# Trunk layer: gated recurrence, windowed attention, pooling, output projection, layer norm

A Trainium2 kernel in raw Bass, and a series of changes to it. Each change is traced through the code, then its result is given.

The kernel works through 2048 positions in four blocks of 512, and every engine runs its own loop over the blocks. In a block the tensor engine issues 26 input units (`project`) and 8 output units (`project_out`), and forms each product in them by three matmuls over operands split into a high and a low part. The scalar engine evacuates the input units' PSUM banks and makes the high parts of inputs and weights, while the vector engine makes their low parts and does most of the elementwise work. The smaller steps of attention, pooling and recurrence are placed by `schedule` in the middle of a unit or after it, and the tensor, scalar and vector engines follow the same table. Counting semaphores with a fixed number of increments per block order the engines, and the sync queue loads weights and inputs and stores the rows.

## The inputs

The reference program's inputs, by name, type and shape:

~~~text
x: float32 [1, 2048, 1024]
w_in: float32 [1, 1024, 3328]
b_in: float32 [1, 3328]
lb_logits: float32 [1, 512]
a_norm_gain: float32 [1, 512]
pool_w: float32 [1, 4, 64, 64]
pool_scale: float32 [1, 256]
attn_sinks: float32 [1, 4]
w_out: float32 [1, 1024, 1024]
b_out: float32 [1, 1024]
ln_gain: float32 [1, 1024]
ln_bias: float32 [1, 1024]
~~~

## The kernel

This version passes the check below. Parts that the changes do not touch are left out, as marked.

~~~python
from contextlib import ExitStack
import numpy as np
import concourse.bass as bass
from concourse import mybir
F32 = mybir.dt.float32
F32R = mybir.dt.float32r
I32 = mybir.dt.int32
ALU = mybir.AluOpType
ACT = mybir.ActivationFunctionType
AX = mybir.AxisListType
P = 128
D = 1024
SEQ = 2048
TB = 512
BLOCKS = SEQ // TB
KT = D // P
A_HEADS, B_TILES, KV = 4, 2, 2
HD = 64
EPS = 1e-5
F_FLOOR = 1e-6
NEG = -1e30
ALPHA = 2.0 ** 0.25
SCALE = HD ** -0.5
EXP_CAP = 2.0 ** 60
POOL_WINDOWS = (2, 4, 8, 16)
PAD = 16
CHUNK = 128
CHUNKS = TB // CHUNK
PAIRS = TB // P
LEVELS = (8, 16, 32, 64)
IN_UNITS = 26
OUT_UNITS = 8
UNITS = IN_UNITS + OUT_UNITS
XP = KT // 2
ROWS = TB // P
U_CQ, U_CK, U_CV, U_B = 0, 2, 3, 4
U_HEAD = (6, 10, 14, 18)
U_LOGITS = 5
U_GATE = (9, 13, 17, 21, 22, 23, 24, 25)
CHAINS = tuple(sorted(U_GATE + U_HEAD + tuple(u + 1 for u in U_HEAD)))
M_C, M_B, M_A = 0, 2, 4
PR_BIN, PR_LB, PR_GAIN, PR_PSC, PR_SINK = 0, 26, 30, 34, 36
PR_N = 40
K_ID, K_MEAN, K_R16, K_R128, K_PEN, K_CORR, K_WINV, K_MASK = 0, 128, 256, 768, 1280, 1408, 1440, 1442
K_N = K_MASK + 128 + 4 * 64
# ... lines 46 to 51 left out
    def heads(base, g):
        return np.concatenate([base + (j * 2 + g) * HD + np.arange(HD) for j in range(KV)])
# ... lines 54 to 61 left out
def mixing_order():
    tiles = [2 * 256 + 256 + np.concatenate([(j * 2 + g) * HD + np.arange(HD) for j in range(KV)]) for g in range(2)]
    tiles += [512 + t * P + np.arange(P) for t in range(B_TILES)]
    return tiles + [h * P + np.arange(P) for h in range(A_HEADS)]
# ... lines 66 to 84 left out
def schedule():
    table = [([], []) for _ in range(UNITS)]
    MID, AFTER = 0, 1
    def put(n, half, *step):
        table[n][half].append(step)
    for h, u in enumerate(U_HEAD):
        for c in range(CHUNKS):
            put(u + 5 + c, MID, "chunk_out", h, c)
            put(u + 4 + c, MID if c else AFTER, "chunk_scores", h, c)
        put(u + 8, AFTER, "norm", h)
    put(4, AFTER, "v_turn", 0)
    put(5, MID, "v_turn", 1)
    for p in range(PAIRS):
        put(7 + p, AFTER, "attend", p)
    for p in range(PAIRS):
        put(U_LOGITS + 1 + p, MID, "normalise", p)
        put(U_LOGITS + 2 + p, MID, "p_turn", p)
    for p in range(PAIRS):
        put(U_LOGITS + p, AFTER, "logits", p)
    for t in range(B_TILES):
        put(6 + t, AFTER, "windows", t)
        put(8 + t, MID, "pool_mix", t)
    for c, u in enumerate(CHAINS):
        put(u + 1, MID, "sigmoid", c)
        put(u + (2 if u in (U_GATE[0], U_GATE[-1]) else 1), MID, "use_sigmoid", c)
    for h, u in enumerate(U_HEAD):
        put(u + 1, AFTER, "log_decay", h)
        put(u + 2, MID, "differences", h)
        put(u + 2, AFTER, "exponentials", h)
        put(u + 3, MID, "products", h)
    for s in range(ROWS):
        put(25 + s, AFTER, "residual", s)
    put(IN_UNITS + 3, AFTER, "take_rows", 0)
    return table
def unit_bank(n):
    return n if n < 4 else n % 2
def w_slot(u):
    u %= UNITS
    return 1 if u == UNITS - 1 else u % 3
HEAD_PIECES = [("w", 0), ("w", 1), ("w", 2)]
SPLITS = [[("w", n + 3)] for n in range(IN_UNITS)]
SPLITS += [[("x", XP + j), ("w", IN_UNITS + 3 + j)] for j in range(XP)]
SPLITS += [[], [("w", 33)], [("w", 34)], [("w", 35), ("w", 36)]]
BODY_PIECES = [p for after in SPLITS for p in after]
AHEAD_LOADS = 2
PER = {
# ... lines 131 to 143 left out
AHEAD = ("y_taken", "out_landed")
def trunk_kernel(nc, xt, xr, w, params, consts, pool_w, b_out, ln_gain, ln_bias, out):
    S_TABLE = schedule()
    with ExitStack() as ctx:
        def sb(name, shape, dt=F32):
            return ctx.enter_context(nc.sbuf_tensor(name, shape, dt))
        def bank(n):
            return ctx.enter_context(nc.psum_tensor(f"bank{n}", [P, 512], F32))
        sem = {name: ctx.enter_context(nc.semaphore(name)) for name in PER}
        raw_in = [ctx.enter_context(nc.semaphore(f"raw_in{i}")) for i in range(2)]
        first_x_in = [ctx.enter_context(nc.semaphore(f"first_x_in{j}")) for j in range(XP)]
        params_in = ctx.enter_context(nc.semaphore("params_in"))
        consts_in = ctx.enter_context(nc.semaphore("consts_in"))
        rest_in = ctx.enter_context(nc.semaphore("rest_in"))
        dve_ready = ctx.enter_context(nc.semaphore("dve_setup"))
        act_ready = ctx.enter_context(nc.semaphore("act_setup"))
        dve_step = ctx.enter_context(nc.semaphore("dve_step"))
        act_step = ctx.enter_context(nc.semaphore("act_step"))
# ... lines 162 to 218 left out
        def nth(b, name, n):
            return b * PER[name] + (n + (PER[name] if name in AHEAD else 0))
        def nth_before(b, name, n):
            return b * PER[name] + n
        def used_event(n):
            if n in U_GATE:
                return "mix_ready", U_GATE.index(n) + 1
            return "sig_used", 1 + [u for u in CHAINS if u not in U_GATE].index(n)
        block = ctx.enter_context(nc.Block())
        @block.sync
        def _(sp):
            pieces = HEAD_PIECES + BODY_PIECES + BODY_PIECES[:AHEAD_LOADS]
            def load(b, i):
                kind, n = pieces[i]
                if i >= 2:
                    k2, n2 = pieces[i - 2]
                    if b is None:
                        sp.wait_ge(sem[f"{k2}_lo"], n2 + 1)
                    else:
                        if i - 2 >= len(HEAD_PIECES) + len(BODY_PIECES):
                            n2 += PER[f"{k2}_lo"]
                        sp.wait_ge(sem[f"{k2}_lo"], nth(b, f"{k2}_lo", n2 + 1))
                src = w[n % UNITS] if kind == "w" else xt[b + 1, n - XP]
                sp.dma_start(raw[i % 2][:], src).then_inc(raw_in[i % 2], 16)
            load(None, 0)
            for j in range(XP):
                sp.dma_start(mixed[:, 2 * j:2 * j + 2, :], xt[0, j].rearrange("p (a t) -> p a t", a=2)).then_inc(first_x_in[j], 16)
            load(None, 1)
            sp.dma_start(par[:], params).then_inc(params_in, 16)
            load(None, 2)
            sp.dma_start(kc[:], consts).then_inc(consts_in, 16)
            for i in range(len(HEAD_PIECES), len(HEAD_PIECES) + AHEAD_LOADS):
                load(None, i)
            with sp.Fori(0, BLOCKS) as b:
                for i in range(len(HEAD_PIECES) + AHEAD_LOADS, len(pieces)):
                    load(b, i)
                    if pieces[i] == ("w", 26):
                        sp.wait_ge(sem["chunk_done"], nth(b, "chunk_done", 12))
                        sp.wait_ge(sem["out_landed"], nth_before(b, "out_landed", 16 * ROWS))
                    if pieces[i] in (("w", 26), ("w", 27)):
                        for s in range(2 * pieces[i][1] - 52, 2 * pieces[i][1] - 50):
                            sp.dma_start(rows[:, s, :], xr[b, s]).then_inc(sem["x_in"], 16)
                for i in range(2):
                    sp.wait_ge(sem["pool_row"], nth(b, "pool_row", i + 1))
                    sp.dma_start(out[b, i], rows[:, i, :]).then_inc(sem["out_landed"], 16)
                    sp.wait_ge(sem["dve_row"], nth(b, "dve_row", i + 1))
                    sp.dma_start(out[b, 2 + i], rows[:, 2 + i, :]).then_inc(sem["out_landed"], 16)
            sp.wait_ge(sem["out_landed"], PER["out_landed"] * (BLOCKS + 1))
            total = len(HEAD_PIECES) + AHEAD_LOADS + BLOCKS * len(BODY_PIECES)
            for i in range(2):
                sp.wait_ge(raw_in[i], 16 * ((total + 1 - i) // 2))
        @block.gpsimd
        def _(pool):
            pool.sem_inc(sem["out_landed"], PER["out_landed"])
            pool.wait_ge(rest_in, 16 * 7)
            with pool.Fori(0, BLOCKS) as b:
                for s in range(2):
                    pool.wait_ge(sem["scaled"], nth(b, "scaled", s + 1))
                    nc.gpsimd.tensor_tensor(rows[:, s, :], rows[:, s, :], beta[:], ALU.add).then_inc(sem["pool_row"], 1)
        @block.tensor
        def _(pe):
            def project(b, n, mid):
# ... lines 281 to 283 left out
                if n < 4:
                    pe.wait_ge(sem["y_taken"], nth_before(b, "y_taken", n + 1))
                else:
                    pe.wait_ge(sem["proj_taken"], nth(b, "proj_taken", n - 3 if n < 6 else n - 1))
                for kt in range(KT):
                    if n == 0 and kt % 2 == 0:
                        pe.wait_ge(sem["x_lo"], nth(b, "x_lo", kt // 2 + 1))
                    if kt == KT // 2:
                        mid()
                    if kt == KT - 1 and 0 < n - U_LOGITS < PAIRS:
                        pe.wait_ge(sem["p_exp"], nth(b, "p_exp", n - U_LOGITS))
                    c = slice(kt * P, kt * P + P)
                    for step, (wx, xx) in enumerate(((w_hi, xt_hi), (w_hi, xt_lo), (w_lo, xt_hi))):
                        mm = nc.tensor.matmul(o[:], wx[ws][:, c], xx[:, kt, :],
                                              start=(kt == 0 and step == 0), stop=(kt == KT - 1 and step == 2))
                mm.then_inc(sem["unit_done"], 1)
            def project_out(b, n, mid):
                half, kp = divmod(n - IN_UNITS, 4)
# ... lines 302 to 304 left out
                if half == 1 and kp == 0:
                    pe.wait_ge(sem["o_taken"], nth(b, "o_taken", 16))
                    pe.wait_ge(sem["state_ready"], nth(b, "state_ready", 16))
                    pe.wait_ge(sem["mean_taken"], nth(b, "mean_taken", A_HEADS))
                    pe.wait_ge(sem["p_exp"], nth(b, "p_exp", PAIRS))
                for j in range(2):
                    if j == 1:
                        mid()
                    for s in range(ROWS):
                        if n == IN_UNITS and j == 0:
                            if s < 2:
                                pe.wait_ge(sem["proj_taken"], nth(b, "proj_taken", IN_UNITS - 1 + s))
                            elif s == 2:
                                pe.wait_ge(sem["scores_taken"], nth(b, "scores_taken", 16))
                            else:
                                pe.wait_ge(sem["turn_taken"], nth(b, "turn_taken", 16))
                        for step, (mx, wx) in enumerate(((mix_hi, w_hi), (mix_hi, w_lo), (mix_lo, w_hi))):
                            mm = nc.tensor.matmul(banks[4 * half + s][:], mx[:, 2 * kp + j, s * P:s * P + P],
                                                  wx[ws][:, j * 512:j * 512 + 512],
                                                  start=(kp == 0 and j == 0 and step == 0),
                                                  stop=(kp == 3 and j == 1 and step == 2))
                mm.then_inc(sem["unit_done"], 1)
            def v_turn(b, e):
                if e == 0:
                    pe.wait_ge(sem["proj_taken"], nth(b, "proj_taken", U_CV + 1))
                    pe.wait_ge(dve_ready, 2)
                    pe.wait_ge(consts_in, 16)
                    pe.wait_ge(sem["y_taken"], nth_before(b, "y_taken", 2 * ROWS))
                for p in range(PAIRS):
                    mm = nc.tensor.transpose(banks[2 + e][:, p * P:p * P + P], vt_[:, p * P + e * HD:p * P + e * HD + P], ident)
                mm.then_inc(sem["v_turned"], 1)
            def logits(b, p):
                for j in range(KV):
                    r = slice(j * HD, j * HD + HD)
                    for e in range(2):
                        at = p * P + e * HD
                        for g in range(2):
                            mm = nc.tensor.matmul(banks[6 + j][e * HD:e * HD + HD, g * P:g * P + P],
                                                  qt[g][r, at:at + HD], kt_[r, at:at + P], start=True, stop=True)
                mm.then_inc(sem["logits_done"], 1)
            def p_turn(b, p):
                pe.wait_ge(sem["p_ready"], nth(b, "p_ready", p + 1))
                if p:
                    pe.wait_ge(sem["pt_taken"], nth(b, "pt_taken", p))
                for h in range(4):
                    mm = nc.tensor.transpose(banks[4][:, h * P:h * P + P], prob[p % 2][:, h * P:h * P + P], ident)
                mm.then_inc(sem["p_turned"], 1)
            def attend(b, p):
                pe.wait_ge(sem["pt_taken"], nth(b, "pt_taken", p + 1))
                if p == 0:
                    pe.wait_ge(sem["v_taken"], nth(b, "v_taken", 2))
                else:
                    pe.wait_ge(sem["attend_taken"], nth(b, "attend_taken", p))
                pv = pt.rearrange("k (j g e t) -> k j g e t", j=2, g=2, e=2)
                ov = banks[5][:, 0:2 * P].rearrange("d (g e t) -> d g e t", g=2, e=2)
                for j in range(KV):
                    r = slice(j * HD, j * HD + HD)
                    for e in range(2):
                        mm = nc.tensor.matmul(ov[r, :, e, :], v_win[e][:, p * P + j * HD:p * P + j * HD + HD],
                                              pv[:, j, :, e, :], start=True, stop=True)
                mm.then_inc(sem["attend_done"], 1)
            def pool_mix(b, t):
                pe.wait_ge(rest_in, 16 * 7)
                pe.wait_ge(sem["pooled"], nth(b, "pooled", t + 1))
                pe.wait_ge(sem["v_taken"], nth(b, "v_taken", t + 1))
                nc.tensor.matmul(banks[2 + t][:], pw[:, t, :], pooled[t][:], start=True, stop=True).then_inc(sem["pool_done"], 1)
            def chunk_scores(b, h, c):
                i = h * CHUNKS + c
                hb = heads[h % 2]
                t = slice(c * CHUNK, c * CHUNK + CHUNK)
                if c == 0:
                    pe.wait_ge(sem["prep_done"], nth(b, "prep_done", h + 1))
                    pe.wait_ge(sem["proj_taken"], nth(b, "proj_taken", U_HEAD[h] + 3))
                if i == 0:
                    pe.wait_ge(sem["pool_taken"], nth(b, "pool_taken", B_TILES))
# ... lines 380 to 390 left out
            def chunk_out(b, h, c):
# ... lines 392 to 403 left out
                nc.tensor.matmul(banks[4][:, 0:P], vn, sct[i % 2][:], start=True, stop=False)
                nc.tensor.matmul(banks[4][:, 0:P], state[:, h, :], hb[:, N_QIN, t], start=False, stop=True).then_inc(sem["chunk_done"], 1)
            def norm(b, h):
                pe.wait_ge(sem["o_taken"], nth(b, "o_taken", h * CHUNKS + CHUNKS))
                if h:
                    pe.wait_ge(sem["mean_taken"], nth(b, "mean_taken", h))
                nc.tensor.matmul(banks[6][:], mean_w, osq[h % 2][:], start=True, stop=True).then_inc(sem["mean_done"], 1)
            steps = {"v_turn": v_turn, "logits": logits, "p_turn": p_turn, "attend": attend, "pool_mix": pool_mix,
                     "chunk_scores": chunk_scores, "chunk_out": chunk_out, "norm": norm}
            def run(b, todo):
                for name, *at in todo:
                    if name in steps:
                        steps[name](b, *at)
            with pe.Fori(0, BLOCKS) as b:
                for n in range(UNITS):
                    (project if n < IN_UNITS else project_out)(b, n, lambda: run(b, S_TABLE[n][0]))
                    run(b, S_TABLE[n][1])
        @block.scalar
        def _(act):
            own = [0]
            def counted():
                own[0] += 1
                return 1
            act.preload_act_table_set("natural_log_exp_and_others")
            def high_x(j, src):
                j %= XP
                nc.scalar.activation(xt_hi[:, 2 * j:2 * j + 2, :], src, ACT.Copy).then_inc(sem["x_hi"], 1)
            def high_w(u, src):
                nc.scalar.activation(w_hi[w_slot(u)][:], src[:], ACT.Copy).then_inc(sem["w_hi"], 1)
            landed_count = [0, 0]
            def split_high(b, i, kind, n):
                landed_count[i % 2] += 1
                if b is None:
                    act.wait_ge(raw_in[i % 2], 16 * landed_count[i % 2])
                else:
                    act.wait_ge(raw_in[i % 2], b * (8 * len(BODY_PIECES)) + 16 * landed_count[i % 2])
                if kind == "x":
                    high_x(n, raw[i % 2][:].rearrange("p (a t) -> p a t", a=2))
                else:
                    high_w(n, raw[i % 2])
            split_high(None, 0, *HEAD_PIECES[0])
            for j in range(XP):
                act.wait_ge(first_x_in[j], 16)
                high_x(j, mixed[:, 2 * j:2 * j + 2, :])
            for i in (1, 2):
                split_high(None, i, *HEAD_PIECES[i])
            act.wait_ge(dve_ready, 1)
            for g in range(4):
                r = slice((g % 2) * HD, (g % 2) * HD + HD)
                act.dma_start(pw[r, g // 2, r], pool_w[g]).then_inc(rest_in, 16)
            for dst, src in ((bout, b_out), (gain, ln_gain), (beta, ln_bias)):
                act.dma_start(dst[:], src.partition_broadcast(P)).then_inc(rest_in, 16)
            nc.scalar.activation(lb_tmp[:, 1, :], lb_tmp[:, 0, :], ACT.Exp).then_inc(act_ready, 1)
            act.wait_ge(dve_ready, 2)
            act.wait_ge(params_in, 16)
            def bias(n):
                return par[:, PR_BIN + n:PR_BIN + n + 1]
            def take_unit(b, n):
                src = banks[unit_bank(n)][:]
                if n in CHAINS:
                    c = CHAINS.index(n)
                    if c >= 2:
                        name, count = used_event(CHAINS[c - 2])
                        act.wait_ge(sem[name], nth(b, name, count))
                    if n not in U_HEAD:
                        nc.scalar.activation(lin[c % 2][:], src, ACT.Identity, bias=bias(n))
                    nc.scalar.activation(sig[c % 2][:], src, ACT.Exp, bias=nbin[:, n:n + 1], scale=-1.0).then_inc(sem["proj_taken"], 1)
                    return
                if n < U_CK:
                    dst = qt[n - U_CQ]
                elif n == U_CK:
                    dst = kt_[:, HD:HD + TB]
                elif n == U_CV:
                    dst = vt_[:, HD:HD + TB]
                elif n < U_HEAD[0]:
                    dst = ub[:, n - U_B, PAD:PAD + TB]
                else:
                    h = U_HEAD.index(n - 2)
                    dst = heads[h % 2][:, N_V, :]
                    if h == 1:
                        act.wait_ge(sem["attend_done"], nth(b, "attend_done", PAIRS))
                    elif h >= 2:
                        act.wait_ge(sem["chunk_done"], nth(b, "chunk_done", 4 * (h - 1)))
                nc.scalar.activation(dst, src, ACT.Identity, bias=bias(n)).then_inc(sem["proj_taken"], 1)
            def sigmoid(b, c):
                act.wait_ge(sem["d_ready"], nth(b, "d_ready", c + 1))
                nc.scalar.activation(sig[c % 2][:], sig[c % 2][:], ACT.Ln).then_inc(act_step, counted())
                act.wait_ge(act_step, own[0])
                nc.scalar.activation(sig[c % 2][:], sig[c % 2][:], ACT.Exp, scale=-1.0).then_inc(sem["sig_ready"], 1)
            def v_turn(b, e):
                act.wait_ge(sem["v_turned"], nth(b, "v_turned", e + 1))
                nc.scalar.activation(v_win[e], banks[2 + e][:], ACT.Copy).then_inc(sem["v_taken"], 1)
            def logits(b, p):
                act.wait_ge(sem["max_ready"], nth(b, "max_ready", p + 1))
                for h in range(4):
                    j, g = divmod(h, 2)
                    nc.scalar.activation(prob[p % 2][:, h * P:h * P + P], banks[6 + j][:, g * P:g * P + P], ACT.Exp,
                                         bias=nm[:, p % 2, h:h + 1], scale=SCALE, accum_out=den[:, p % 2, h:h + 1])
                ins = nc.scalar.activation(es[:, p % 2, :], es[:, p % 2, :], ACT.Exp)
                ins.then_inc(sem["p_exp"], 1)
            def p_turn(b, p):
                act.wait_ge(sem["p_turned"], nth(b, "p_turned", p + 1))
                if p:
                    act.wait_ge(sem["attend_done"], nth(b, "attend_done", p))
                nc.scalar.activation(pt, banks[4][:], ACT.Copy).then_inc(sem["pt_taken"], 1)
# ... lines 509 to 516 left out
            def pool_mix(b, t):
                act.wait_ge(sem["pool_done"], nth(b, "pool_done", t + 1))
                nc.scalar.activation(mixed[:, M_B + t, :], banks[2 + t][:], ACT.Copy,
                                     scale=par[:, PR_PSC + t:PR_PSC + t + 1]).then_inc(sem["pool_taken"], 1)
            def log_decay(b, h):
                act.wait_ge(sem["floored"], nth(b, "floored", h + 1))
                nc.scalar.activation(logf[:], logf[:], ACT.Ln).then_inc(sem["logf_ready"], 1)
# ... lines 524 to 538 left out
            def chunk_scores(b, h, c):
                i = h * CHUNKS + c
                act.wait_ge(sem["turned"], nth(b, "turned", i + 1))
                if i >= 2:
                    act.wait_ge(sem["chunk_done"], nth(b, "chunk_done", i - 1))
                nc.scalar.activation(kv_nat[i % 2][:], banks[3][:, 0:2 * P], ACT.Copy).then_inc(sem["turn_taken"], 1)
# ... lines 545 to 553 left out
            def norm(b, h):
                act.wait_ge(sem["mean_done"], nth(b, "mean_done", h + 1))
                nc.scalar.activation(osq[h % 2][:], banks[6][:], ACT.Ln, bias=eps[:]).then_inc(sem["mean_taken"], 1)
                act.wait_ge(sem["mean_taken"], nth(b, "mean_taken", h + 1))
                nc.scalar.activation(osq[h % 2][:], osq[h % 2][:], ACT.Exp, scale=-0.5).then_inc(sem["inv_ready"], 1)
            steps = {"v_turn": v_turn, "logits": logits, "p_turn": p_turn, "attend": attend, "pool_mix": pool_mix, "sigmoid": sigmoid,
                     "log_decay": log_decay, "exponentials": exponentials, "chunk_scores": chunk_scores, "chunk_out": chunk_out, "norm": norm}
            def run(b, todo):
                for name, *at in todo:
                    if name in steps:
                        steps[name](b, *at)
            with act.Fori(0, BLOCKS) as b:
                i = len(HEAD_PIECES)
                for n in range(UNITS):
                    run(b, S_TABLE[n][0])
                    act.wait_ge(sem["unit_done"], nth(b, "unit_done", n + 1))
                    if n < IN_UNITS:
                        take_unit(b, n)
                    for piece in SPLITS[n]:
                        split_high(b, i, *piece)
                        i += 1
                    run(b, S_TABLE[n][1])
                for half in range(2):
                    two = slice(2 * half, 2 * half + 2)
                    act.wait_ge(sem["var_ready"], nth(b, "var_ready", half + 1))
                    nc.scalar.activation(rstd[:, two], mv[:, two, 1], ACT.Ln, bias=eps[:]).then_inc(act_step, counted())
                    act.wait_ge(act_step, own[0])
                    nc.scalar.activation(rstd[:, two], rstd[:, two], ACT.Exp, scale=-0.5).then_inc(sem["rstd_ready"], 1)
                    if half == 0:
                        act.wait_ge(sem["nmr_ready"], nth(b, "nmr_ready", 1))
                        for s in range(2):
                            nc.scalar.activation(rows[:, s, :], rows[:, s, :], ACT.Identity, bias=nmr[:, s:s + 1],
                                                 scale=rstd[:, s:s + 1]).then_inc(sem["normed"], 1)
                act.sem_clear(act_step)
                own[0] = 0
        @block.vector
        def _(dve):
            own = [0]
            def counted():
                own[0] += 1
                return 1
            dve.sem_inc(sem["y_taken"], PER["y_taken"])
            for buf in (pw, state, sct[0], sct[1], kt_, vt_, ub):
                nc.vector.memset(buf[:], 0.0).then_inc(dve_step, counted())
            nc.vector.memset(eps[:], EPS).then_inc(dve_step, counted())
            def split_low(b, i, kind, n):
                if b is None:
                    dve.wait_ge(sem[f"{kind}_hi"], n + 1)
                else:
                    dve.wait_ge(sem[f"{kind}_hi"], nth(b, f"{kind}_hi", n + 1))
                if kind == "w":
                    nc.vector.tensor_tensor(w_lo[w_slot(n)][:], raw[i % 2][:], w_hi[w_slot(n)][:].bitcast(F32), ALU.subtract).then_inc(sem["w_lo"], 1)
                else:
                    low_x(n % XP, raw[i % 2][:].rearrange("p (a t) -> p a t", a=2))
            def low_x(j, src):
                pair = slice(2 * j, 2 * j + 2)
                nc.vector.tensor_tensor(xt_lo[:, pair, :], src, xt_hi[:, pair, :].bitcast(F32), ALU.subtract).then_inc(sem["x_lo"], 1)
            split_low(None, 0, *HEAD_PIECES[0])
            for j in range(XP):
                dve.wait_ge(sem["x_hi"], j + 1)
                low_x(j, mixed[:, 2 * j:2 * j + 2, :])
            split_low(None, 1, *HEAD_PIECES[1])
            dve.wait_ge(params_in, 16)
            dve.wait_ge(dve_step, own[0])
            logit = par[:, PR_LB:PR_LB + A_HEADS]
            nc.vector.tensor_tensor(lb_tmp[:, 0, :], logit, logit, ALU.subtract).then_inc(dve_ready, 1)
            split_low(None, 2, *HEAD_PIECES[2])
            nc.vector.tensor_scalar(nbin[:], par[:, PR_BIN:PR_BIN + IN_UNITS], -1.0, None, ALU.mult).then_inc(dve_step, counted())
            nc.vector.tensor_scalar(nsink[:], par[:, PR_SINK:PR_SINK + 4], -1.0, None, ALU.mult).then_inc(dve_step, counted())
            dve.wait_ge(act_ready, 1)
            nc.vector.reciprocal(lb_tmp[:, 2, :], lb_tmp[:, 1, :]).then_inc(dve_step, counted())
            dve.wait_ge(dve_step, own[0])
            nc.vector.tensor_tensor(lb_tmp[:, 2, :], lb_tmp[:, 1, :], lb_tmp[:, 2, :], ALU.mult).then_inc(dve_step, counted())
            dve.wait_ge(dve_step, own[0])
            nc.vector.tensor_tensor(lb[:], lb_tmp[:, 2, :], lb_tmp[:, 2, :], ALU.subtract).then_inc(dve_step, counted())
# ... lines 629 to 635 left out
            def start_sigmoid(b, c):
                dve.wait_ge(sem["proj_taken"], nth(b, "proj_taken", CHAINS[c] + 1))
                nc.vector.tensor_scalar(sig[c % 2][:], sig[c % 2][:], EXP_CAP, 1.0, ALU.min, ALU.add).then_inc(sem["d_ready"], 1)
# ... lines 639 to 664 left out
            def windows(b, t):
# ... lines 666 to 669 left out
                u = ub[:, t, :]
                nc.vector.tensor_tensor(a[:, 1:n], u[:, 1:n], u[:, 0:n - 1], ALU.add).then_inc(dve_step, counted())
                dve.wait_ge(dve_step, own[0])
                r = hi_ if t == 0 else slice(0, P)
                nc.vector.tensor_tensor(c[r, 3:n], a[r, 3:n], a[r, 1:n - 2], ALU.add).then_inc(dve_step, counted())
                dve.wait_ge(dve_step, own[0])
                if t == 1:
                    nc.vector.tensor_tensor(a[:, 7:n], c[:, 7:n], c[:, 3:n - 4], ALU.add).then_inc(dve_step, counted())
                    dve.wait_ge(dve_step, own[0])
                    nc.vector.tensor_tensor(c[hi_, 15:n], a[hi_, 15:n], a[hi_, 7:n - 8], ALU.add).then_inc(dve_step, counted())
                    dve.wait_ge(dve_step, own[0])
                for r, s in ((lo_, a), (hi_, c)):
                    nc.vector.tensor_tensor(s[r, PAD:2 * PAD], s[r, PAD:2 * PAD],
                                                 kc[r, K_CORR + t * PAD:K_CORR + (t + 1) * PAD], ALU.mult).then_inc(dve_step, counted())
                dve.wait_ge(dve_step, own[0])
                for r, s in ((lo_, a), (hi_, c)):
# ... lines 686 to 690 left out
                dve.wait_ge(sem["pooled"], nth(b, "pooled", t + 1))
                nc.vector.tensor_copy(ub[:, t, 0:PAD], ub[:, t, TB:TB + PAD])
                nc.vector.memset(kc[:, K_CORR + t * PAD:K_CORR + (t + 1) * PAD], 1.0)
            def logits(b, p):
                dve.wait_ge(sem["logits_done"], nth(b, "logits_done", p + 1))
                if p == 0:
                    dve.wait_ge(consts_in, 16)
                    for j in range(KV):
                        v = banks[6 + j][:, 0:2 * P].rearrange("q (g s) -> q g s", g=2)
                        nc.vector.tensor_tensor(v, v, kc[:, K_PEN:K_PEN + P].unsqueeze(1).broadcast_to([P, 2, P]), ALU.add).then_inc(dve_step, counted())
                    dve.wait_ge(dve_step, own[0])
                    nc.vector.memset(kc[:, K_PEN:K_PEN + P], 0.0).then_inc(dve_step, counted())
                for j in range(KV):
                    nc.vector.tensor_reduce(cmax[:, p % 2, 2 * j:2 * j + 2],
                                                 banks[6 + j][:, 0:2 * P].rearrange("q (g s) -> q g s", g=2), AX.X, ALU.max).then_inc(dve_step, counted())
                dve.wait_ge(dve_step, own[0])
                nc.vector.scalar_tensor_tensor(out=nm[:, p % 2, :], in0=cmax[:, p % 2, :], scalar=-SCALE, in1=nsink[:],
                                                    op0=ALU.mult, op1=ALU.min).then_inc(dve_step, counted())
                dve.wait_ge(dve_step, own[0])
                nc.vector.tensor_tensor(es[:, p % 2, :], nm[:, p % 2, :], nsink[:], ALU.subtract).then_inc(sem["max_ready"], 1)
            def normalise(b, p):
                dve.wait_ge(sem["p_exp"], nth(b, "p_exp", p + 1))
                nc.vector.tensor_tensor(den[:, p % 2, :], den[:, p % 2, :], es[:, p % 2, :], ALU.add).then_inc(dve_step, counted())
                dve.wait_ge(dve_step, own[0])
                nc.vector.reciprocal(rden[:, p % 2, :], den[:, p % 2, :]).then_inc(dve_step, counted())
                dve.wait_ge(dve_step, own[0])
                v = prob[p % 2].rearrange("q (h s) -> q h s", h=4)
                nc.vector.tensor_tensor(v, v, rden[:, p % 2, :].unsqueeze(2).broadcast_to([P, 4, P]), ALU.mult).then_inc(sem["p_ready"], 1)
            def differences(b, h):
                hb = heads[h % 2]
                dve.wait_ge(sem["logf_ready"], nth(b, "logf_ready", h + 1))
                if h == 0:
                    dve.wait_ge(sem["out_landed"], nth_before(b, "out_landed", 16 * ROWS))
                if h == 1:
                    dve.wait_ge(sem["attend_done"], nth(b, "attend_done", PAIRS))
# ... lines 726 to 731 left out
                def minus(dst, src, seg, at, n=None):
                    n = n or seg
                    v = src[:].rearrange("d (g t) -> d g t", t=seg)
                    return nc.vector.tensor_tensor(dst.rearrange("d (g t) -> d g t", t=seg)[:, :, 0:n], v[:, :, 0:n],
                                                   v[:, :, at:at + 1].broadcast_to([P, TB // seg, n]), ALU.subtract)
# ... lines 737 to 756 left out
            def chunk_scores(b, h, c):
                i = h * CHUNKS + c
                dve.wait_ge(sem["scores_done"], nth(b, "scores_done", i + 1))
                if i >= 2:
                    dve.wait_ge(sem["chunk_done"], nth(b, "chunk_done", i - 1))
                nc.vector.tensor_copy(sct[i % 2][0:64, 64:P], banks[2][0:64, P + 192:P + 256]).then_inc(dve_step, counted())
                dve.wait_ge(dve_step, own[0])
                nc.vector.copy_predicated(sct[i % 2][:], masks[:, 0:P], banks[2][:, 0:P]).then_inc(dve_step, counted())
                dve.wait_ge(dve_step, own[0])
                for n, lv in enumerate(LEVELS[:-1]):
# ... lines 767 to 774 left out
            def chunk_out(b, h, c):
                i = h * CHUNKS + c
                dve.wait_ge(sem["chunk_done"], nth(b, "chunk_done", i + 1))
                last = c * CHUNK + CHUNK - 1
                nc.vector.scalar_tensor_tensor(out=state[:, h, :], in0=state[:, h, :], scalar=heads[h % 2][:, N_EIN, last:last + 1],
                                               in1=banks[5][:, 0:P], op0=ALU.mult, op1=ALU.add).then_inc(sem["state_ready"], 1)
            def norm(b, h):
                dve.wait_ge(sem["inv_ready"], nth(b, "inv_ready", h + 1))
                m = mixed[:, M_A + h, :]
                nc.vector.scalar_tensor_tensor(out=m, in0=m, scalar=par[:, PR_GAIN + h:PR_GAIN + h + 1], in1=osq[h % 2][:],
                                               op0=ALU.mult, op1=ALU.mult).then_inc(sem["norm_done"], 1)
            def residual(b, s):
                dve.wait_ge(rest_in, 16 * 7)
                dve.wait_ge(sem["x_in"], nth(b, "x_in", 16 * ROWS))
                nc.vector.scalar_tensor_tensor(out=rows[:, s, :], in0=rows[:, s, :], scalar=ALPHA, in1=bout[:],
                                                    op0=ALU.mult, op1=ALU.add).then_inc(dve_step, counted())
            def take_two(b, half, s0):
                cols = slice(512 * half, 512 * half + 512)
                for s in (s0, s0 + 1):
                    r = rows[:, s, cols]
                    nc.vector.tensor_tensor(r, banks[4 * half + s][:], r, ALU.add).then_inc(sem["y_taken"], 1)
                for s in (s0, s0 + 1):
                    dve.wait_ge(sem["y_taken"], nth(b, "y_taken", 4 * half + s + 1))
                    nc.vector.bn_stats(stats[:, s, half, :], rows[:, s, cols]).then_inc(dve_step, counted())
            def take_rows(b, half):
                dve.wait_ge(sem["unit_done"], nth(b, "unit_done", IN_UNITS + 4))
                dve.wait_ge(dve_step, own[0])
                for s in (0, 2):
                    take_two(b, half, s)
            def moments(s0):
                two = slice(s0, s0 + 2)
                dve.wait_ge(dve_step, own[0])
                for s in (s0, s0 + 1):
                    nc.vector.bn_aggr(mv[:, s, :], stats[:, s, :, :].rearrange("p a c -> p (a c)")).then_inc(dve_step, counted())
                dve.wait_ge(dve_step, own[0])
                nc.vector.tensor_scalar(nmr[:, two], mv[:, two, 0], -1.0, None, ALU.mult).then_inc(sem["var_ready"], 1)
            def last_rows(b):
                dve.wait_ge(sem["unit_done"], nth(b, "unit_done", UNITS))
                take_two(b, 1, 0)
                moments(0)
                take_two(b, 1, 2)
                dve.wait_ge(sem["rstd_ready"], nth(b, "rstd_ready", 1))
                nc.vector.tensor_tensor(nmr[:, 0:2], nmr[:, 0:2], rstd[:, 0:2], ALU.mult).then_inc(sem["nmr_ready"], 1)
                moments(2)
                for s in range(2):
                    dve.wait_ge(sem["normed"], nth(b, "normed", s + 1))
                    nc.vector.tensor_tensor(rows[:, s, :], rows[:, s, :], gain[:], ALU.mult).then_inc(sem["scaled"], 1)
                dve.wait_ge(sem["var_ready"], nth(b, "var_ready", 2))
                for s in (2, 3):
                    nc.vector.scalar_tensor_tensor(out=rows[:, s, :], in0=rows[:, s, :], scalar=nmr[:, s:s + 1], in1=gain[:],
                                                   op0=ALU.add, op1=ALU.mult).then_inc(dve_step, counted())
                    if s == 2:
                        dve.wait_ge(sem["rstd_ready"], nth(b, "rstd_ready", 2))
                    dve.wait_ge(dve_step, own[0])
                    nc.vector.scalar_tensor_tensor(out=rows[:, s, :], in0=rows[:, s, :], scalar=rstd[:, s:s + 1], in1=beta[:],
                                                   op0=ALU.mult, op1=ALU.add).then_inc(sem["dve_row"], 1)
            steps = {"windows": windows, "logits": logits, "normalise": normalise, "differences": differences, "products": products,
                     "use_sigmoid": use_sigmoid, "chunk_scores": chunk_scores, "chunk_out": chunk_out, "norm": norm,
                     "residual": residual, "take_rows": take_rows}
            def run(b, todo):
                for name, *at in todo:
                    if name in steps:
                        steps[name](b, *at)
            with dve.Fori(0, BLOCKS) as b:
# ... lines 839 to 841 left out
                    if n in CHAINS:
                        start_sigmoid(b, CHAINS.index(n))
                    for piece in SPLITS[n]:
                        split_low(b, i, *piece)
                        i += 1
                    run(b, S_TABLE[n][1])
                last_rows(b)
                dve.sem_clear(dve_step)
                own[0] = 0
def kernel(x, w_in, b_in, lb_logits, a_norm_gain, pool_w, pool_scale, attn_sinks, w_out, b_out, ln_gain, ln_bias):
    import concourse.bacc as _bacc
    from concourse.bass_utils import run_bass_kernel_spmd as _run
    x, w_in, w_out = np.asarray(x)[0], np.asarray(w_in)[0], np.asarray(w_out)[0]
    xt = x.reshape(BLOCKS, TB, XP, 2, P).transpose(0, 2, 4, 3, 1).reshape(BLOCKS, XP, P, 2 * TB)
    xt = np.concatenate([xt, xt[:1]])
    xr = x.reshape(BLOCKS, ROWS, P, D)
    cols = column_order()
    w_units = [w_in[:, c].reshape(KT, P, P).transpose(1, 0, 2).reshape(P, KT * P) for c in cols]
    wo = w_out[np.concatenate(mixing_order())].reshape(4, 2, P, 2, 512)
    w_units += [wo[kp, :, :, half].transpose(1, 0, 2).reshape(P, 1024) for half in range(2) for kp in range(4)]
    params = np.concatenate([
        np.asarray(b_in)[0][np.stack(cols)].T,
        np.asarray(lb_logits)[0].reshape(A_HEADS, P).T,
        np.asarray(a_norm_gain)[0].reshape(A_HEADS, P).T,
        np.asarray(pool_scale)[0].reshape(B_TILES, P).T,
        np.broadcast_to(np.asarray(attn_sinks)[0][None, :], (P, 4)),
    ], axis=1)
    arrays = {"xt": xt, "xr": xr, "w": np.stack(w_units), "params": params, "consts": constants(),
              "pool_w": np.asarray(pool_w)[0], "b_out": np.asarray(b_out)[0], "ln_gain": np.asarray(ln_gain)[0],
              "ln_bias": np.asarray(ln_bias)[0]}
    arrays = {name: np.ascontiguousarray(a) for name, a in arrays.items()}
    nc = _bacc.Bacc("TRN2", target_bir_lowering=False, num_devices=1)
    args = [nc.dram_tensor(name, a.shape, mybir.dt.from_np(a.dtype), kind="ExternalInput").ap() for name, a in arrays.items()]
    out = nc.dram_tensor("out", (BLOCKS, ROWS, P, D), F32, kind="ExternalOutput").ap()
    trunk_kernel(nc, *args, out)
    r = _run(nc, [arrays], core_ids=[0])
    return r.results[0]["out"].reshape(1, SEQ, D)
~~~

## The check

Each version is built for the chip and then run in the instruction-level simulator with its race detector on. The run must end, and the outputs must be finite and agree with the reference within bounds. A version can fail by a data race (a PSUM bank conflict among them), a semaphore race, a deadlock, NaN or inf, wrong values, a read of memory that it has not written, or a refusal by the build. The simulator fills memory that was never written with NaN and refuses most reads of bytes that still belong to an earlier tile.

## Change 1, to the kernel above

~~~diff
--- before.py
+++ after.py
@@ -35,7 +35,7 @@
 ROWS = TB // P
 U_CQ, U_CK, U_CV, U_B = 0, 2, 3, 4
 U_HEAD = (6, 10, 14, 18)
-U_LOGITS = 5
+U_LOGITS = 3
 U_GATE = (9, 13, 17, 21, 22, 23, 24, 25)
 CHAINS = tuple(sorted(U_GATE + U_HEAD + tuple(u + 1 for u in U_HEAD)))
 M_C, M_B, M_A = 0, 2, 4
@@ -91,22 +91,23 @@
         for c in range(CHUNKS):
             put(u + 5 + c, MID, "chunk_out", h, c)
             put(u + 4 + c, MID if c else AFTER, "chunk_scores", h, c)
+    for h, u in enumerate(U_HEAD):
         put(u + 8, AFTER, "norm", h)
-    put(4, AFTER, "v_turn", 0)
-    put(5, MID, "v_turn", 1)
+    put(U_CV + 1, MID, "v_turn", 0)
+    put(U_CV + 1, AFTER, "v_turn", 1)
     for p in range(PAIRS):
-        put(7 + p, AFTER, "attend", p)
+        put(U_LOGITS + 2 + p, AFTER, "attend", p)
     for p in range(PAIRS):
         put(U_LOGITS + 1 + p, MID, "normalise", p)
         put(U_LOGITS + 2 + p, MID, "p_turn", p)
     for p in range(PAIRS):
         put(U_LOGITS + p, AFTER, "logits", p)
     for t in range(B_TILES):
-        put(6 + t, AFTER, "windows", t)
-        put(8 + t, MID, "pool_mix", t)
+        put(U_B + 1 + t, MID, "windows", t)
+        put(U_B + 3 + t, MID, "pool_mix", t)
     for c, u in enumerate(CHAINS):
         put(u + 1, MID, "sigmoid", c)
-        put(u + (2 if u in (U_GATE[0], U_GATE[-1]) else 1), MID, "use_sigmoid", c)
+        put(u + (2 if u == U_GATE[-1] else 1), MID, "use_sigmoid", c)
     for h, u in enumerate(U_HEAD):
         put(u + 1, AFTER, "log_decay", h)
         put(u + 2, MID, "differences", h)
@@ -290,6 +291,11 @@
                         pe.wait_ge(sem["x_lo"], nth(b, "x_lo", kt // 2 + 1))
                     if kt == KT // 2:
                         mid()
+                    if kt == KT - 1 and n == U_LOGITS:
+                        pe.wait_ge(sem["proj_taken"], nth(b, "proj_taken", U_CK + 1))
+                        pe.wait_ge(sem["y_taken"], nth_before(b, "y_taken", 2 * ROWS))
+                        pe.wait_ge(dve_ready, 2)
+                        pe.wait_ge(consts_in, 16)
                     if kt == KT - 1 and 0 < n - U_LOGITS < PAIRS:
                         pe.wait_ge(sem["p_exp"], nth(b, "p_exp", n - U_LOGITS))
                     c = slice(kt * P, kt * P + P)
@@ -327,9 +333,6 @@
             def v_turn(b, e):
                 if e == 0:
                     pe.wait_ge(sem["proj_taken"], nth(b, "proj_taken", U_CV + 1))
-                    pe.wait_ge(dve_ready, 2)
-                    pe.wait_ge(consts_in, 16)
-                    pe.wait_ge(sem["y_taken"], nth_before(b, "y_taken", 2 * ROWS))
                 for p in range(PAIRS):
                     mm = nc.tensor.transpose(banks[2 + e][:, p * P:p * P + P], vt_[:, p * P + e * HD:p * P + e * HD + P], ident)
                 mm.then_inc(sem["v_turned"], 1)
~~~

The change moves the attention steps, the v_turn transposes, the windows and pool_mix steps and the first gate's use_sigmoid to earlier places in the table, and moves three waits from v_turn into project. Two things are to be checked: whether logits writes banks[6] and banks[7] only after the previous block's y_taken reaches its full count, and whether each moved step follows its producers in every engine's order without a cycle of waits.

`project_out` with half 1 writes `banks[4 + s]` for s = 0 to 3. `take_two` adds one to `y_taken` per s and half, 8 in a block, and `dve.sem_inc(sem["y_taken"], PER["y_taken"])` stands in for a block before the first. The new wait for `2 * ROWS` sits in unit 3 at kt = 7, and logits 0 is the AFTER step of unit 3. The tensor engine therefore passes the full count before it first writes `banks[6]` and `banks[7]`. Pairs 1 to 3 also await `p_exp` 1 to 3 in units 4 to 6.

The same point awaits `proj_taken` 3, which covers `qt` and `kt_`, and also `dve_ready` and `consts_in`. `v_turn` 0 and 1 belong to unit 4, behind `proj_taken` 4, which the scalar engine gives in its unit 3. Pair p has logits after unit 3 + p, normalise inside 4 + p, p_turn inside 5 + p and attend after 5 + p. `windows` t follows the unit that fills `ub` by one, `pool_mix` t comes two units later, and sigmoid 2 precedes its use in unit 10. The tensor, scalar and vector engines read this one table, so these waits point backwards and close no circle. Splitting the loop also puts chunk_scores of head h + 1 with c = 0 in front of norm h after the same unit, and the printed waits of chunk_scores name nothing that norm gives.

Verdict: it passes the check.

Result: the version passed the check.

## Change 2, to the kernel above

~~~diff
--- before.py
+++ after.py
@@ -427,7 +427,8 @@
             act.preload_act_table_set("natural_log_exp_and_others")
             def high_x(j, src):
                 j %= XP
-                nc.scalar.activation(xt_hi[:, 2 * j:2 * j + 2, :], src, ACT.Copy).then_inc(sem["x_hi"], 1)
+                nc.scalar.activation(xt_hi[:, 2 * j:2 * j + 2, :], src[:].rearrange("p (a t) -> p a t", a=2),
+                                     ACT.Copy).then_inc(sem["x_hi"], 1)
             def high_w(u, src):
                 nc.scalar.activation(w_hi[w_slot(u)][:], src[:], ACT.Copy).then_inc(sem["w_hi"], 1)
             landed_count = [0, 0]
@@ -437,29 +438,23 @@
                     act.wait_ge(raw_in[i % 2], 16 * landed_count[i % 2])
                 else:
                     act.wait_ge(raw_in[i % 2], b * (8 * len(BODY_PIECES)) + 16 * landed_count[i % 2])
-                if kind == "x":
-                    high_x(n, raw[i % 2][:].rearrange("p (a t) -> p a t", a=2))
-                else:
-                    high_w(n, raw[i % 2])
-            split_high(None, 0, *HEAD_PIECES[0])
-            for j in range(XP):
-                act.wait_ge(first_x_in[j], 16)
-                high_x(j, mixed[:, 2 * j:2 * j + 2, :])
-            for i in (1, 2):
-                split_high(None, i, *HEAD_PIECES[i])
-            act.wait_ge(dve_ready, 1)
-            for g in range(4):
-                r = slice((g % 2) * HD, (g % 2) * HD + HD)
-                act.dma_start(pw[r, g // 2, r], pool_w[g]).then_inc(rest_in, 16)
-            for dst, src in ((bout, b_out), (gain, ln_gain), (beta, ln_bias)):
-                act.dma_start(dst[:], src.partition_broadcast(P)).then_inc(rest_in, 16)
-            nc.scalar.activation(lb_tmp[:, 1, :], lb_tmp[:, 0, :], ACT.Exp).then_inc(act_ready, 1)
+                (high_x if kind == "x" else high_w)(n, raw[i % 2])
+            for i, (kind, n) in enumerate(HEAD_PIECES):
+                split_high(None, i, kind, n)
+                if i == 0:
+                    act.wait_ge(dve_ready, 1)
+                    for g in range(4):
+                        r = slice((g % 2) * HD, (g % 2) * HD + HD)
+                        act.dma_start(pw[r, g // 2, r], pool_w[g]).then_inc(params_in, 16)
+                    for dst, src in ((bout, b_out), (gain, ln_gain), (beta, ln_bias)):
+                        act.dma_start(dst[:], src.partition_broadcast(P)).then_inc(params_in, 16)
+                    nc.scalar.activation(lb_tmp[:, 1, :], lb_tmp[:, 0, :], ACT.Exp).then_inc(act_ready, 1)
+            act.wait_ge(params_in, 16 * 9)
             act.wait_ge(dve_ready, 2)
-            act.wait_ge(params_in, 16)
             def bias(n):
                 return par[:, PR_BIN + n:PR_BIN + n + 1]
             def take_unit(b, n):
-                src = banks[unit_bank(n)][:]
+                src = banks[n % 2][:]
                 if n in CHAINS:
                     c = CHAINS.index(n)
                     if c >= 2:
@@ -573,17 +568,14 @@
                         split_high(b, i, *piece)
                         i += 1
                     run(b, S_TABLE[n][1])
-                for half in range(2):
-                    two = slice(2 * half, 2 * half + 2)
-                    act.wait_ge(sem["var_ready"], nth(b, "var_ready", half + 1))
-                    nc.scalar.activation(rstd[:, two], mv[:, two, 1], ACT.Ln, bias=eps[:]).then_inc(act_step, counted())
-                    act.wait_ge(act_step, own[0])
-                    nc.scalar.activation(rstd[:, two], rstd[:, two], ACT.Exp, scale=-0.5).then_inc(sem["rstd_ready"], 1)
-                    if half == 0:
-                        act.wait_ge(sem["nmr_ready"], nth(b, "nmr_ready", 1))
-                        for s in range(2):
-                            nc.scalar.activation(rows[:, s, :], rows[:, s, :], ACT.Identity, bias=nmr[:, s:s + 1],
-                                                 scale=rstd[:, s:s + 1]).then_inc(sem["normed"], 1)
+                act.wait_ge(sem["var_ready"], nth(b, "var_ready", 1))
+                nc.scalar.activation(rstd[:], mv[:, :, 1], ACT.Ln, bias=eps[:]).then_inc(act_step, counted())
+                act.wait_ge(act_step, own[0])
+                nc.scalar.activation(rstd[:], rstd[:], ACT.Exp, scale=-0.5).then_inc(sem["rstd_ready"], 1)
+                act.wait_ge(sem["nmr_ready"], nth(b, "nmr_ready", 1))
+                for s in range(ROWS):
+                    nc.scalar.activation(rows[:, s, :], rows[:, s, :], ACT.Identity, bias=nmr[:, s:s + 1],
+                                         scale=rstd[:, s:s + 1]).then_inc(sem["normed"], 1)
                 act.sem_clear(act_step)
                 own[0] = 0
         @block.vector
@@ -593,9 +585,11 @@
                 own[0] += 1
                 return 1
             dve.sem_inc(sem["y_taken"], PER["y_taken"])
-            for buf in (pw, state, sct[0], sct[1], kt_, vt_, ub):
-                nc.vector.memset(buf[:], 0.0).then_inc(dve_step, counted())
-            nc.vector.memset(eps[:], EPS).then_inc(dve_step, counted())
+            dve.wait_ge(params_in, 16 * 2)
+            logit = par[:, PR_LB:PR_LB + A_HEADS]
+            nc.vector.memset(pw[:], 0.0).then_inc(dve_step, counted())
+            dve.wait_ge(dve_step, own[0])
+            nc.vector.tensor_tensor(lb_tmp[:, 0, :], logit, logit, ALU.subtract).then_inc(dve_ready, 1)
             def split_low(b, i, kind, n):
                 if b is None:
                     dve.wait_ge(sem[f"{kind}_hi"], n + 1)
~~~

The change rewrites the scalar and vector engines' setup around params_in, merges the two halves of the final normalisation on the scalar engine, and makes take_unit read banks[n % 2]. Two things are to be checked: whether params_in can reach the counts awaited before dve_ready and after the loads, and whether banks[n % 2] is the bank that project fills for every unit n.

`sp.dma_start(par[:], params).then_inc(params_in, 16)` adds 16 to `params_in`, while the load of `kc` adds to `consts_in`. The diff lets the scalar engine's seven loads add 7 * 16 = 112 more, and they stand behind `act.wait_ge(dve_ready, 1)`. After its `sem_inc` the vector engine now stands at `dve.wait_ge(params_in, 16 * 2)`, in front of the `tensor_tensor` that gives the first `dve_ready`.

The circle closes in the setup. The sync queue brings `params_in` to 16, and the vector engine needs 32. The next 16 would come from the scalar engine's first `pw` load. The scalar engine splits piece 0 and then stands at `dve_ready` 1 with the count at 0, and that increment lies behind the vector engine's own wait. Neither moves. Past this point `act.wait_ge(params_in, 16 * 9)` would ask for 144 where 16 + 112 = 128.

`unit_bank(n)` returns n below 4, so the results of units 2 and 3 belong to banks 2 and 3, whereas `banks[n % 2]` reads banks 0 and 1. This second fault lies in the block loop, which the scalar engine does not reach, so the deadlock comes first.

Verdict: it deadlocks.

Result: the version deadlocked.

~~~text
DeadlockException: Deadlock detected!
simulate(): machine quiescent with 13 timeline(s) still parked — deadlock:
  Core 0: DVE waits for ACT, ACT waits for DVE.
  The program has branches, so an instruction said to be still to come may never run.
  Core 0: DVE is stuck at I-2530 (Memset, kernel.py:590): params_in (Sem157) is 16 and must be >= 32. ACT I-1787 (DMACopy, kernel.py:448) would add 16, but ACT is stuck at it; 6 more instructions would add to it.
  Core 0: ACT is stuck at I-1787 (DMACopy, kernel.py:448): dve_setup (Sem160) is 0 and must be >= 1. DVE I-2532 (TensorTensor, kernel.py:592) would add 1, but comes 1 instruction after I-2530, where DVE is stuck; 2 more instructions would add to it.
  Core 0: PL is stuck at I-29
~~~

## Change 3, to the kernel above

~~~diff
--- before.py
+++ after.py
@@ -694,7 +694,6 @@
             def logits(b, p):
                 dve.wait_ge(sem["logits_done"], nth(b, "logits_done", p + 1))
                 if p == 0:
-                    dve.wait_ge(consts_in, 16)
                     for j in range(KV):
                         v = banks[6 + j][:, 0:2 * P].rearrange("q (g s) -> q g s", g=2)
                         nc.vector.tensor_tensor(v, v, kc[:, K_PEN:K_PEN + P].unsqueeze(1).broadcast_to([P, 2, P]), ALU.add).then_inc(dve_step, counted())
@@ -784,50 +783,20 @@
                 nc.vector.scalar_tensor_tensor(out=m, in0=m, scalar=par[:, PR_GAIN + h:PR_GAIN + h + 1], in1=osq[h % 2][:],
                                                op0=ALU.mult, op1=ALU.mult).then_inc(sem["norm_done"], 1)
             def residual(b, s):
-                dve.wait_ge(rest_in, 16 * 7)
                 dve.wait_ge(sem["x_in"], nth(b, "x_in", 16 * ROWS))
                 nc.vector.scalar_tensor_tensor(out=rows[:, s, :], in0=rows[:, s, :], scalar=ALPHA, in1=bout[:],
                                                     op0=ALU.mult, op1=ALU.add).then_inc(dve_step, counted())
-            def take_two(b, half, s0):
+            def take_rows(b, half):
+                dve.wait_ge(sem["unit_done"], nth(b, "unit_done", IN_UNITS + 4 * half + 4))
                 cols = slice(512 * half, 512 * half + 512)
-                for s in (s0, s0 + 1):
+                if half == 0:
+                    dve.wait_ge(dve_step, own[0])
+                for s in range(ROWS):
                     r = rows[:, s, cols]
                     nc.vector.tensor_tensor(r, banks[4 * half + s][:], r, ALU.add).then_inc(sem["y_taken"], 1)
-                for s in (s0, s0 + 1):
+                for s in range(ROWS):
                     dve.wait_ge(sem["y_taken"], nth(b, "y_taken", 4 * half + s + 1))
                     nc.vector.bn_stats(stats[:, s, half, :], rows[:, s, cols]).then_inc(dve_step, counted())
-            def take_rows(b, half):
-                dve.wait_ge(sem["unit_done"], nth(b, "unit_done", IN_UNITS + 4))
-                dve.wait_ge(dve_step, own[0])
-                for s in (0, 2):
-                    take_two(b, half, s)
-            def moments(s0):
-                two = slice(s0, s0 + 2)
-                dve.wait_ge(dve_step, own[0])
-                for s in (s0, s0 + 1):
-                    nc.vector.bn_aggr(mv[:, s, :], stats[:, s, :, :].rearrange("p a c -> p (a c)")).then_inc(dve_step, counted())
-                dve.wait_ge(dve_step, own[0])
-                nc.vector.tensor_scalar(nmr[:, two], mv[:, two, 0], -1.0, None, ALU.mult).then_inc(sem["var_ready"], 1)
-            def last_rows(b):
-                dve.wait_ge(sem["unit_done"], nth(b, "unit_done", UNITS))
-                take_two(b, 1, 0)
-                moments(0)
-                take_two(b, 1, 2)
-                dve.wait_ge(sem["rstd_ready"], nth(b, "rstd_ready", 1))
-                nc.vector.tensor_tensor(nmr[:, 0:2], nmr[:, 0:2], rstd[:, 0:2], ALU.mult).then_inc(sem["nmr_ready"], 1)
-                moments(2)
-                for s in range(2):
-                    dve.wait_ge(sem["normed"], nth(b, "normed", s + 1))
-                    nc.vector.tensor_tensor(rows[:, s, :], rows[:, s, :], gain[:], ALU.mult).then_inc(sem["scaled"], 1)
-                dve.wait_ge(sem["var_ready"], nth(b, "var_ready", 2))
-                for s in (2, 3):
-                    nc.vector.scalar_tensor_tensor(out=rows[:, s, :], in0=rows[:, s, :], scalar=nmr[:, s:s + 1], in1=gain[:],
-                                                   op0=ALU.add, op1=ALU.mult).then_inc(dve_step, counted())
-                    if s == 2:
-                        dve.wait_ge(sem["rstd_ready"], nth(b, "rstd_ready", 2))
-                    dve.wait_ge(dve_step, own[0])
-                    nc.vector.scalar_tensor_tensor(out=rows[:, s, :], in0=rows[:, s, :], scalar=rstd[:, s:s + 1], in1=beta[:],
-                                                   op0=ALU.mult, op1=ALU.add).then_inc(sem["dve_row"], 1)
             steps = {"windows": windows, "logits": logits, "normalise": normalise, "differences": differences, "products": products,
                      "use_sigmoid": use_sigmoid, "chunk_scores": chunk_scores, "chunk_out": chunk_out, "norm": norm,
                      "residual": residual, "take_rows": take_rows}
@@ -845,7 +814,16 @@
                         split_low(b, i, *piece)
                         i += 1
                     run(b, S_TABLE[n][1])
-                last_rows(b)
+                dve.wait_ge(dve_step, own[0])
+                for s in range(ROWS):
+                    nc.vector.bn_aggr(mv[:, s, :], stats[:, s, :, :].rearrange("p a c -> p (a c)")).then_inc(dve_step, counted())
+                dve.wait_ge(dve_step, own[0])
+                nc.vector.tensor_scalar(nmr[:], mv[:, :, 0], -1.0, None, ALU.mult).then_inc(sem["var_ready"], 1)
+                dve.wait_ge(sem["rstd_ready"], nth(b, "rstd_ready", 1))
+                nc.vector.tensor_tensor(nmr[:], nmr[:], rstd[:], ALU.mult).then_inc(sem["nmr_ready"], 1)
+                for s in range(ROWS):
+                    dve.wait_ge(sem["normed"], nth(b, "normed", s + 1))
+                    nc.vector.tensor_tensor(rows[:, s, :], rows[:, s, :], gain[:], ALU.mult).then_inc(sem["scaled"], 1)
                 dve.sem_clear(dve_step)
                 own[0] = 0
 def kernel(x, w_in, b_in, lb_logits, a_norm_gain, pool_w, pool_scale, attn_sinks, w_out, b_out, ln_gain, ln_bias):
~~~

The change replaces last_rows on the vector engine with one tail over all four rows, gives take_rows both halves, and drops the consts_in and rest_in waits there. Two things are to be checked: whether the second half of banks is added into rows and counted on y_taken in every block, and whether var_ready, scaled and dve_row still receive the counts that the other engines await.

`schedule` holds one entry for this step, `put(IN_UNITS + 3, AFTER, "take_rows", 0)`. Half 1 was taken by `take_two(b, 1, 0)` and `take_two(b, 1, 2)` inside `last_rows`. The new tail opens with a wait on `dve_step` and goes straight to `bn_aggr`. `banks[4]` to `banks[7]` are thus not added into `rows`, `y_taken` gains 4 in a block in place of 8, and `bn_stats(stats[:, s, half, :]` runs with half 0 only.

In block 0 the first `bn_aggr` reads `stats[:, s, :, :]`, both halves, for s = 0. Half 1 of that row has not been written, so the read touches uninitialised memory and the run stops there.

The counts are broken too. `var_ready` gains one per block where the scalar engine awaits two. The new loop has four increments of `scaled` where two are awaited, and `dve_row`, which the sync queue awaits, loses its increments with `last_rows`. The vector engine issues that `bn_aggr` ahead of its first `var_ready` in the block, and the sync queue awaits `dve_row` after the block's loads, so the unwritten read is met first. The dropped waits bring no earlier race: in the tensor engine's order `v_turn` awaits `consts_in` before `logits_done` is given, and `pool_mix` awaits `rest_in` before the `chunk_done` 12 that the sync queue awaits ahead of `x_in`.

Verdict: it reads memory that it has not written, or goes out of bounds.

Result: the version read memory that it had not written, or went out of bounds.

~~~text
RuntimeError: Attempt to read data for sbuf tensor stats (id: 56) accessed memory that's partially uninitialized
~~~
